# A change to a kernel

A Trainium2 kernel in Tile. Each change is traced through the code before it is run; then its result is given, and at the end why.

## The inputs

From the reference program:

~~~python
D_MODEL = 1024
BATCH = 1
SEQ = 512
DEPTH = 2
N_META = 16
CHUNK = 64
PAD = CHUNK - N_META
CONV_K = 4
RET_HEADS = 4
RET_DK = D_MODEL // 8
RET_DV = D_MODEL // 4
RET_QK = RET_HEADS * RET_DK
RET_VW = RET_HEADS * RET_DV
ROPE_BASE = 10000.0
GDN_HEADS = 4
GDN_DK = D_MODEL // 8
GDN_DV = D_MODEL // 4
GDN_QK = GDN_HEADS * GDN_DK
GDN_VW = GDN_HEADS * GDN_DV
AB_SIZES = (RET_QK, RET_QK, RET_VW, RET_VW, GDN_QK, GDN_QK, GDN_VW, GDN_HEADS, GDN_HEADS, GDN_VW)
AB_IN = 2 * RET_QK + 2 * RET_VW + 2 * GDN_QK + 2 * GDN_VW + 2 * GDN_HEADS
AB_OUT = RET_VW + GDN_VW
SSD_DINNER = 2 * D_MODEL
SSD_HEADDIM = 64
SSD_HEADS = SSD_DINNER // SSD_HEADDIM
SSD_GROUPS = 4
SSD_HPG = SSD_HEADS // SSD_GROUPS
SSD_DSTATE = 128
SSD_GN = SSD_GROUPS * SSD_DSTATE
SSD_CONV_CH = SSD_DINNER + 2 * SSD_GN
SSD_IN = SSD_DINNER + SSD_CONV_CH + SSD_HEADS
D_FF = 4 * D_MODEL
DN_ALPHA = (2 * DEPTH) ** 0.25
DN_BETA = (8 * DEPTH) ** -0.25
N_AB = (DEPTH + 1) // 2
N_C = DEPTH // 2
~~~

The reference program's inputs, by name, type and shape:

~~~text
x: float32 [1, 512, 1024]
meta_tokens: float32 [16, 1024]
ab_w_in: float32 [1, 1024, 6152]
ab_ret_gn_w: float32 [1, 1024]
ab_conv_q: float32 [1, 4, 512]
ab_conv_k: float32 [1, 4, 512]
ab_conv_v: float32 [1, 4, 1024]
ab_A_log: float32 [1, 4]
ab_dt_bias: float32 [1, 4]
ab_gdn_norm_w: float32 [1, 256]
ab_w_out: float32 [1, 2048, 1024]
c_w_in: float32 [1, 1024, 5152]
c_conv_w: float32 [1, 4, 3072]
c_conv_b: float32 [1, 3072]
c_A_log: float32 [1, 32]
c_dt_bias: float32 [1, 32]
c_D: float32 [1, 32]
c_norm_w: float32 [1, 2048]
c_w_out: float32 [1, 2048, 1024]
mlp_w1: float32 [2, 1024, 4096]
mlp_w2: float32 [2, 4096, 1024]
ln1_w: float32 [2, 1024]
ln1_b: float32 [2, 1024]
ln2_w: float32 [2, 1024]
ln2_b: float32 [2, 1024]
~~~

## The kernel

This version passes the check below. Parts that the changes do not touch are left out, as marked.

~~~python
import math
from contextlib import ExitStack
import numpy as np
import concourse.bacc as bacc
import concourse.bass as bass
import concourse.tile as tile
from concourse import mybir
from concourse._compat import with_exitstack
from concourse.bass_utils import run_bass_kernel_spmd
F32 = mybir.dt.float32
F32R = mybir.dt.float32r
AF = mybir.ActivationFunctionType
ALU = mybir.AluOpType
ADD, SUB, MUL, MIN, MAX, POW = ALU.add, ALU.subtract, ALU.mult, ALU.min, ALU.max, ALU.pow
P = 128
D = 1024
SEQ = 512
NMETA = 16
L = SEQ + NMETA
KT = D // P
FF = 4 * D
WARM = 3
ORDERED = {mybir.EngineType.DVE, mybir.EngineType.Activation, mybir.EngineType.Pool}
DN_ALPHA = 4.0 ** 0.25
LN_EPS = 1e-5
GN_EPS = 1e-5
RMS_EPS = 1e-6
QS = 128.0 ** -0.5
GAMMA = [1.0 - 2.0 ** (-5 - i) for i in range(4)]
HALF0 = ((0, 272), (272, 256))
HALF0N = (272, 256)
CH = ((0, 16), (16, 128), (144, 128), (272, 128), (400, 128))
PP_LN = 0
PP_GCONV = 48
PP_SCONV = PP_GCONV + 64
PP_SBIAS = PP_SCONV + 96
PP_GN = PP_SBIAS + 24
PP_GDN = PP_GN + 8
PP_CN = PP_GDN + 2
PP_D = PP_CN + 16
PP_COLS = PP_D + 16
HALVED = (PP_GCONV, PP_CN + 16)
C_ID, C_TRIU, C_LS, C_M32, C_ONE = [i * P for i in range(5)]
C_V = 5 * P
C_COLS = C_V + 5
R_D, R_Q, R_K, R_COS, R_SIN = 0, 512, 1024, 1032, 1032 + L
R_COLS = 1032 + 2 * L
@with_exitstack
def trunk(ctx: ExitStack, tc: tile.TileContext, a, out):
    nc = tc.nc
    V, G, S, T, SY = nc.vector, nc.gpsimd, nc.scalar, nc.tensor, nc.sync
    sb = ctx.enter_context(tc.tile_pool(name="sb", bufs=1))
    ps = ctx.enter_context(tc.tile_pool(name="ps", bufs=1, space=bass.MemoryType.PSUM))
    dr = ctx.enter_context(tc.tile_pool(name="dr", bufs=1, space=bass.MemoryType.DRAM))
    count = [0]
    def nm(p):
        count[0] += 1
        return f"{p}{count[0]}"
    NBUF = {"s": 40, "m": 24, "n": 40, "row": 3}
    def tl(tag, cols, dt=F32, part=P):
        return sb.tile([part, cols], dt, tag=tag, bufs=NBUF[tag], name=nm(tag))
    def one(name, cols, part=P, dt=F32):
        return sb.tile([part, cols], dt, tag=name, bufs=1, name=name)
    def pm(cols, part=P):
        return ps.tile([part, cols], F32, tag="mm", bufs=3, name=nm("pmm"))
    def px(cols, part=P):
        return ps.tile([part, cols], F32, tag="mx", bufs=5, name=nm("pmx"))
    def bc(ap, n):
        return ap.unsqueeze(2).to_broadcast([ap.shape[0], ap.shape[1], n])
    def bm(ap, n):
        return ap.unsqueeze(1).to_broadcast([ap.shape[0], n, ap.shape[1]])
    def g3(ap, k):
        return ap.rearrange("p (c t) -> p c t", c=k)
    tasks = []
    def spawn(gen):
        tasks.append(gen)
        return gen
    def advance(gen):
        try:
            next(gen)
            return True
        except StopIteration:
            tasks.remove(gen)
            return False
    def tick():
        for gen in list(tasks):
            if gen in tasks:
                advance(gen)
    def drain():
        while tasks:
            tick()
    def wait(cond):
        while not cond():
            yield
    def until(cond):
        while not cond():
            tick()
    cst = one("cst", C_COLS)
    pp = one("pp", PP_COLS)
    rbc = one("rbc", 104)
    cr = sb.tile([P, R_COLS], F32, tag="cr", bufs=1, name="cr")
    ident = cst[:, C_ID:C_ID + P]
    triu = cst[:, C_TRIU:C_TRIU + P]
    ls = cst[:, C_LS:C_LS + P]
    m32 = cst[:, C_M32:C_M32 + P]
    ones = cst[:, C_ONE:C_ONE + P]
    neg5 = one("neg5", 8)
    V.memset(neg5, -0.5)
    def pause(n):
        for _ in range(n):
            yield
    def rsq(dst, src, scale, eps, n, part=P):
        t = tl("n", n, part=part)
        V.tensor_scalar(t, src, scale, eps, op0=MUL, op1=ADD)
        G.tensor_tensor(dst, t, neg5[0:part, 0:n], op=POW)
        return t
    def split(dst_hi, dst_lo, src):
        S.copy(dst_hi, src)
        V.tensor_tensor(dst_lo, src, dst_hi.bitcast(F32), op=SUB)
    def wtile(dt=F32R):
        return sb.tile([P, 1024], dt, tag="w", bufs=12, name=nm("w"))
    def fetch(src, n=1024):
        raw = wtile(F32)
        SY.dma_start(raw[:, :n], src)
        return raw
    def halve(raw, n=1024):
        hi, lo = wtile(), wtile()
        split(hi[:, :n], lo[:, :n], raw[:, :n])
        return [(hi[:, i:i + 512], lo[:, i:i + 512]) for i in range(0, n, 512)]
    def wload(src, n=1024, raw=None):
        return halve(fetch(src, n) if raw is None else raw, n)
    def mm3(o, w, x, first, last):
        T.matmul(o, w[0], x[0], start=first, stop=False)
        T.matmul(o, w[0], x[1], start=False, stop=False)
        T.matmul(o, w[1], x[0], start=False, stop=last)
    def product(o, blks, xs, m=P, k0=0, k1=None, every=8):
        per = 512 // P if m == P else 8
        n = len(xs)
        for k in range(k0, k1 or n):
            hi, lo = blks[k // per]
            c = (k % per) * m
            mm3(o, (hi[:, c:c + m], lo[:, c:c + m]), xs[k], k == 0, k == n - 1)
            if k % every == every - 1 and k < n - 1:
                tick()
    def phase(tiles, rhs, evac, ns, head=0, tail=0, ready=None):
        def both(blks, key):
            o = pm(512)
            product(o, blks, rhs[2], every=4)
            for hf in range(2):
                evac(key, hf, o[:, hf * 256:hf * 256 + 256])
            tick()
        def run(hf, blks, key, m=P):
            o = pm(ns[hf], part=m)
            product(o, blks, rhs[hf], m=m)
            evac(key, hf, o)
            tick()
        n = len(tiles)
        for i0, i1 in [(0, head)] + [(i, i + 1) for i in range(head, n - tail)] + [(n - tail, n)]:
            held = []
            for srcs, *key in tiles[i0:i1]:
                held.append(([b for s in srcs for b in (s if isinstance(s, list) else s() if callable(s) else wload(s))], *key))
                if len(rhs) > 2 and head <= i0 < n - tail:
                    both(*held.pop())
                    continue
                if ready is not None and i0 == 0:
                    until(lambda: ready(0))
                run(0, *held[-1])
            if ready is not None and i0 == 0:
                until(lambda: ready(1))
            for args in held:
                run(1, *args)
    def jobs(lst, rhs, ns, **kw):
        phase(lst, rhs, lambda ev, hf, o: ev(hf, o), ns, **kw)
    def htile():
        return [sb.tile([P, L], F32R, tag=f"h{kind}", bufs=8, name=nm(f"h{kind}")) for kind in "hl"]
    def parts(pair, spans):
        return [tuple(x[:, o:o + n] for x in pair) for o, n in spans]
    zeros = tl("m", 272)
    G.memset(zeros, 0.0)
    warm = px(256)
    for i in range(WARM):
        T.matmul(warm, zeros[:, 0:P], zeros[:, 0:256], start=True, stop=True)
    hx = [htile() for _ in range(KT)]
    h = [[parts(x, [span])[0] for x in hx] for span in HALF0]
    raw_h, raw_w = [], [fetch(a["wg"], 64)]
    for hf, (o, n) in enumerate(HALF0):
        for k in range(KT):
            raw = tl("m", n)
            SY.dma_start(raw, a["xT"][k * P:(k + 1) * P, o:o + n])
            raw_h.append((hf, n, raw))
            if hf == 0 and k == 3:
                raw_w.append(fetch(a["w0"][0]))
    for t, n in ((cst, "cst"), (rbc, "rb"), (pp, "pp")):
        SY.dma_start(t, a[n])
    first_w = [wload(None, 64, raw=raw_w[0])]
    for i, (hf, n, raw) in enumerate(raw_h):
        split(*h[hf][i % KT], raw)
        if i == KT - 1:
            first_w.append(wload(None, raw=raw_w[1]))
    V.tensor_scalar(pp[:, HALVED[0]:HALVED[1]], pp[:, HALVED[0]:HALVED[1]], 0.5, None, op0=MUL)
    def layernorm(r, ns, hf, go, apply, together=False):
        n = ns[hf]
        blocks = [(0, 16), (16, 128), (144, 128)] if n == 272 else [(0, 128), (128, 128)]
        early = 6 if len(blocks) == 2 else 4
        pts, sts = [[] for _ in blocks], [tl("n", 24) for _ in blocks]
        def sums(i, m0, m1):
            (off, bn), pt, st = blocks[i], pts[i], sts[i]
            for m in range(m0, m1):
                if m % 4 == 0:
                    pt.append(px(512))
                T.transpose(pt[m // 4][:bn, (m % 4) * P:(m % 4 + 1) * P], r[m][:, off:off + bn], ident)
            for q in range(m0 // 2, m1 // 2):
                V.bn_stats(st[:bn, q * 6:(q + 1) * 6], pt[q // 2][:bn, q % 2 * 256:q % 2 * 256 + 256])
        yield from wait(lambda: len(r) >= early and go())
        for i in range(len(blocks)):
            sums(i, 0, early)
        yield from wait(lambda: len(r) == KT)
        if together:
            with tc.manual_schedule(engines=ORDERED):
                pend = []
                for i, (off, bn) in enumerate(blocks):
                    sums(i, early, KT)
                    mv, rstd, nm = tl("n", 2), tl("n", 1), tl("n", 1)
                    V.bn_aggr(mv, g3(sts[i], 4))
                    rsq(rstd, mv[:, 1:2], 1.0, LN_EPS, 1)
                    V.tensor_scalar(nm, mv[:, 0:1], -1.0, None, op0=MUL)
                    pend.append((off, pts[i], mv[:, 0:1], nm, rstd))
                apply(pend)
            return
        pend = []
        for i, (off, bn) in enumerate(blocks):
            sums(i, early, KT)
            mv = tl("n", 2)
            V.bn_aggr(mv[:bn], g3(sts[i], 4)[:bn])
            rstd = tl("n", 1)
            rsq(rstd[:bn], mv[:bn, 1:2], 1.0, LN_EPS, 1, part=bn)
            if pend:
                apply(*pend.pop())
            pend.append((off, bn, pts[i], mv[:bn, 0:1], rstd[:bn, 0:1]))
            if off == 16:
                yield from pause(2)
        apply(*pend[0])
    def shift(mean, rstd, bn):
        nb = tl("n", 1)
        V.scalar_tensor_tensor(nb[:bn], mean, -1.0, rstd, op0=MUL, op1=MUL)
        return nb[:bn]
    def norm_after(r, ns, wcol, bcol):
        res, pairs = [[], []], []
        if ns[0] + ns[1] == 512:
            res.append([])
        def task(hf):
            n, norm = ns[hf], []
            def apply(off, bn, pt, mean, rstd):
                row = tl("row", 1024)
                t2 = [row[:, j * 512:(j + 1) * 512] for j in range(2)]
                S.activation(t2[1][:bn], pt[1][:bn, :], AF.Identity, bias=shift(mean, rstd, bn), scale=rstd)
                V.tensor_scalar(t2[0][:bn], pt[0][:bn, :], mean, rstd, op0=SUB, op1=MUL)
                norm.append((off, bn, t2))
            yield from layernorm(r[hf], ns, hf, lambda: hf == 0 or len(res[0]) == KT, apply)
            yield
            for m in range(KT):
                pf = px(n)
                for off, bn, t2 in norm:
                    T.transpose(pf[:, off:off + bn], t2[m // 4][:bn, (m % 4) * P:(m % 4 + 1) * P], ident[:bn, :bn])
                if hf == 0:
                    pairs.append(htile())
                    if len(res) > 2:
                        res[2] += parts(pairs[m], [(0, 512)])
                hi, lo = parts(pairs[m], [(hf * ns[0], n)])[0]
                w, b = pp[:, wcol + m:wcol + m + 1], pp[:, bcol + m:bcol + m + 1]
                S.activation(hi, pf, AF.Identity, bias=b, scale=w)
                t = r[hf][m]
                V.tensor_scalar(t, pf, w, b, op0=MUL, op1=ADD)
                (V if m % 4 == 3 else G).tensor_tensor(lo, t, hi.bitcast(F32), op=SUB)
                res[hf].append((hi, lo))
        for hf in range(2):
            spawn(task(hf))
        return res, pairs, lambda hf: len(res[hf]) == KT
    def residual(hx, offs, ns, early=()):
        r, pre = [{}, {}], [{}, {}]
        for m in early:
            for hf in range(2):
                n, off = ns[hf], offs[hf]
                hi, lo = hx[hf][m]
                t = tl("m", n)
                V.tensor_scalar(t, hi[:, off:off + n].bitcast(F32), DN_ALPHA, None, op0=MUL)
                V.scalar_tensor_tensor(t, lo[:, off:off + n].bitcast(F32), DN_ALPHA, t, op0=MUL, op1=ADD)
                pre[hf][m] = t
        def evac(m, hf, o, last=True):
            n, off = ns[hf], offs[hf]
            if m in pre[hf]:
                t = pre[hf][m]
                V.tensor_tensor(t, t, o, op=ADD)
            else:
                hi, lo = hx[hf][m]
                t = pre[hf][m] = tl("m", n)
                V.scalar_tensor_tensor(t, hi[:, off:off + n].bitcast(F32), DN_ALPHA, o, op0=MUL, op1=ADD)
                V.scalar_tensor_tensor(t, lo[:, off:off + n].bitcast(F32), DN_ALPHA, t, op0=MUL, op1=ADD)
            if last:
                r[hf][m] = t
        return r, evac
    def accumulate(h):
        r, seen = [{}, {}], set()
        def evac(m, hf, o, last=True):
            t = h[hf][m]
            if (m, hf) in seen:
                V.tensor_tensor(t, t, o, op=ADD)
            else:
                V.scalar_tensor_tensor(t, t, DN_ALPHA, o, op0=MUL, op1=ADD)
                seen.add((m, hf))
            if last:
                r[hf][m] = t
        return r, evac
    def combos(h, ns, nh, go, get):
        def quarter(k, c):
            a, b = h[0][k], h[1][k]
            if c == 0:
                return [(0, nh, a[:, 0:nh])]
            cut = ns[0] - nh
            return ([(0, cut, a[:, nh:ns[0]])] if cut else []) + [(cut, nh, b)]
        def diff(out, x, y):
            if not isinstance(y, list):
                y = [(0, nh, y)]
            for o, e, ap in x:
                for o2, e2, ap2 in y:
                    lo, hi = max(o, o2), min(e, e2)
                    if lo < hi:
                        V.tensor_tensor(out[:, lo:hi], ap[:, lo - o:hi - o], ap2[:, lo - o2:hi - o2], op=SUB)
# ... lines 329 to 340 left out
    def mlp(l, hx, h, ns, ready, evac0, pairs, final=None):
        w1, w2 = a["mw1"], a["mw2"]
        nh = (ns[0] + ns[1]) // 2
        NG, GF = 8, 4
        tt = [[None] * 4 for _ in range(4)]
        B = []
        def get(j, k, x):
            hl = tl("s", 2 * nh, F32R)
            split(hl[:, 0:nh], hl[:, nh:2 * nh], x)
            tt[j][k] = hl[:, 0:nh], hl[:, nh:2 * nh]
        def half(k, i):
            return tuple(x[:, i * nh:(i + 1) * nh] for x in pairs[k])
# ... lines 353 to 372 left out
        def second_src(c, m):
            return w2[l, c // 2, m][:, c % 2 * 512:c % 2 * 512 + 512]
        class Unit:
            def __init__(self, c, i, evac):
                self.src = [w1[l, c * GF + i], w1[l, c * GF + i + 2]]
                self.keys, self.evac, self.ops = (i, i + 2), evac, {}
                self.gen = self.prepare()
            def prepare(self):
                t1, t2, x = fetch(self.src[0]), wtile(F32), wtile(F32)
                SY.dma_start(x[:, 0:512], self.src[1][:, 0:512])
                SY.dma_start(t2[:, 512:1024], self.src[1][:, 512:1024])
                a11, a12, s1, a22, s3, s2 = [y[:, i:i + 512] for y in (t1, t2, x) for i in (0, 512)]
                a21 = s3
                yield
                def sp(x):
                    hi, lo = tl("s", 512, F32R), tl("s", 512, F32R)
                    split(hi, lo, x)
                    return hi, lo
# ... lines 391 to 411 left out
                def prod(o, w, b, first, last):
                    w = self.ops[w]
                    for k in range(4):
                        c = slice(k * P, (k + 1) * P)
                        for i, (x, y) in enumerate(((0, 0), (0, 1), (1, 0))):
                            T.matmul(o, w[x][:, c], B[b][k][y], start=first and k == i == 0,
                                     stop=last and k == 3 and i == 2, skip_group_check=True)
# ... lines 419 to 442 left out
        class Four:
            def __init__(self, c, u, m0):
                self.c, self.u, self.m0, self.blks = c, u, m0, []
                self.gen = self.prepare()
            def prepare(self):
                raws = []
                for j in (0, 2):
                    raw = wtile(F32)
                    for i in range(2):
                        SY.dma_start(raw[:, i * 512:i * 512 + 512], second_src(self.c, self.m0 + j + i))
                    raws.append(raw)
                yield
                for raw in raws:
                    self.blks += halve(raw)
                    yield
# ... lines 458 to 473 left out
            def __init__(self):
                self.blks, self.gen = [], self.prepare()
            def prepare(self):
                raws = [fetch(a["w2n"][k * P:(k + 1) * P, :]) for k in range(GF)]
                yield
                for raw in raws:
                    self.blks.append(halve(raw))
                    yield
        groups = [group() for _ in range(NG)]
        def unit(c, i):
            return Unit(c, i, lambda f, hf, o: groups[c][1](f, hf, o, nh))
        def four(c, i):
            return Four(c, groups[c][0], 4 * i)
        stages = [unit(1, 1), four(0, 0), four(0, 1)]
        for c in range(2, NG):
            stages += [unit(c, 0), four(c - 1, 0), unit(c, 1), four(c - 1, 1)]
        last = [four(NG - 1, 0), four(NG - 1, 1)] if final is None else [Rows()]
        gens = [st.gen for st in stages + last]
        spawn(combos(h, ns, nh, lambda: ready(1), get))
        phase([([w1[l, f]], f) for f in range(GF)], hx, groups[0][1], ns, head=3, ready=ready)
        spawn(gens[0])
        phase([([w1[l, GF + f]], f) for f in (0, 2)], hx, groups[1][1], ns)
        until(lambda: "s4" in stages[0].ops and all(x is not None for y in tt for x in y))
        B += [[half(k, 0) for k in range(4)], [half(k, 0) for k in range(4, 8)],
              [half(k, 1) for k in range(4, 8)], tt[3], tt[0], tt[1], tt[2]]
        next(gens[1])
        for i, st in enumerate(stages):
            if i + 2 < len(gens):
                next(gens[i + 2])
            def adv():
                next(gens[i + 1], None)
                tick()
            st.run(adv)
            for _ in gens[i + 1]:
                pass
        for _ in gens[-1]:
            pass
        if final is not None:
            final(groups[-1][0][2], last[0].blks, h)
            return
        blks = last[0].blks + last[1].blks
        phase([([[blks[m]]], m) for m in range(KT)], groups[-1][0], evac0, ns, tail=4)
    def conv_evac(cin, hf, o):
        off, n = HALF0[hf]
        S.copy(cin[:, 3 + off:3 + off + n], o)
    def conv_silu(cin, wc, bcol):
        acc, th = tl("s", L), tl("s", L)
        w = [pp[:, wc + k:wc + k + 1] for k in range(4)]
        S.activation(acc, cin[:, 0:L], AF.Identity, bias=0.0 if bcol is None else pp[:, bcol:bcol + 1], scale=w[0])
        for k in range(1, 4):
            V.scalar_tensor_tensor(acc, cin[:, k:k + L], w[k], acc, op0=MUL, op1=ADD)
        S.activation(th, acc, AF.Tanh)
        f = tl("s", L)
        V.scalar_tensor_tensor(f, th, 1.0, acc, op0=ADD, op1=MUL)
        return f
    def conv_job(src, wc, bcol, done):
        cin = tl("s", L + 3)
        G.memset(cin[:, 0:3], 0.0)
        def evac(hf, o):
            conv_evac(cin, hf, o)
            if hf == 1:
                done(conv_silu(cin, wc, bcol))
        return [src], evac
    def conv_tile(*args):
        jobs([conv_job(*args)], h, HALF0N)
    def softplus(x, n):
        t = [tl("m", n) for i in range(4)]
        V.tensor_scalar(t[0], x, -1.0, None, op0=MUL)
        V.tensor_tensor(t[0], x, t[0], op=MIN)
        S.activation(t[1], t[0], AF.Exp)
        V.tensor_scalar(t[0], t[1], 2.0, None, op0=ADD)
        V.reciprocal(t[0], t[0])
        V.tensor_tensor(t[1], t[1], t[0], op=MUL)
        V.tensor_tensor(t[2], t[1], t[1], op=MUL)
        V.tensor_scalar(t[3], t[2], 1.0 / 17.0, None, op0=MUL)
        for c in (15, 13, 11, 9, 7, 5, 3):
            V.scalar_tensor_tensor(t[3], t[3], 1.0 / c, t[2], op0=ADD, op1=MUL)
        V.scalar_tensor_tensor(t[3], t[3], 1.0, t[1], op0=ADD, op1=MUL)
        V.tensor_scalar(t[0], x, 0.0, None, op0=MAX)
        V.scalar_tensor_tensor(t[0], t[3], 2.0, t[0], op0=MUL, op1=ADD)
        return t[0]
    def gate_job(src, width, task):
        fm = tl("s", L, part=width)
        def evac(hf, o):
            off, n = HALF0[hf]
            S.copy(fm[:, off:off + n], o)
            if hf == 1:
                spawn(task(fm))
        return [src], evac, width
    def gate_task(fm, width):
        pt = px(5 * width)
        tm = tl("m", 5 * width)
        V.memset(tm[:, 0:width], 0.0)
        for c, (off, n) in enumerate(CH):
            T.transpose(pt[:n, c * width:(c + 1) * width], fm[:, off:off + n], ident[:width, :width])
        S.copy(tm[:16, 0:width], pt[:16, 0:width])
        S.copy(tm[:, width:], pt[:, width:5 * width])
        return g3(tm, 5)
    def decay(dt_in, bias, alog, nh):
        n = 5 * nh
        x = tl("m", n)
        V.tensor_tensor(g3(x, 5), dt_in, bm(bias, 5), op=ADD)
        sp = softplus(x, n)
        ae = tl("m", nh)
        S.activation(ae, alog, AF.Exp)
        g = tl("m", n)
        V.scalar_tensor_tensor(g3(g, 5), g3(sp, 5), -1.0, bm(ae, 5), op0=MUL, op1=MUL)
        V.tensor_tensor(g3(g, 5), g3(g, 5), bc(cst[:, C_V:C_V + 5], nh), op=MUL)
        yield from pause(3)
        pt = px(3 * n)
        for i, w in enumerate((triu, ls, ones)):
            T.matmul(pt[:, i * n:(i + 1) * n], w, g, start=True, stop=True)
        ex = tl("s", 3 * n)
        S.activation(ex, pt, AF.Exp)
        return sp, g, pt, ex
    gd = {}
    def gdn_scalars(fm):
        yield
        gat = gate_task(fm, 8)
        beta = g3(one("beta", 20), 5)
        S.activation(beta, gat[:, :, 4:8], AF.Exp, scale=-1.0)
        V.tensor_scalar(beta, beta, 1.0, None, op0=ADD)
        V.reciprocal(beta, beta)
        _, gg, _, gex = yield from decay(gat[:, :, 0:4], rbc[:, 0:4], rbc[:, 4:8], 4)
        gexv = gex.rearrange("p (i c t) -> p i c t", i=3, c=5)
        negc = g3(one("negc", 20), 5)
        V.tensor_scalar(negc, gexv[:, 0], -1.0, None, op0=MUL)
        gd.update(beta=beta, gg=g3(gg, 5), egc=gexv[:, 0], esuf=gexv[:, 1], etot=gexv[:, 2], negc=negc)
    da, dt_ = [dr.tile([17, 129, P], F32, tag=f"d{n}", bufs=1, name=f"d{n}") for n in "at"]
    def zero_fill():
        yield from pause(8)
        zero = tl("row", 731)
        G.memset(zero, 0.0)
        SY.dma_start(da[16, 0:P, :], zero[:, 0:P])
        flat = dt_.rearrange("c s t -> (c s t)").rearrange("(i p f) -> i p f", p=P, f=731)
        for i in range(3):
            yield from pause(5)
            SY.dma_start(flat[i], zero)
    def diag(d):
        v = d[:, :, :]
        return bass.AP(v.tensor, v.offset, [[32 * P + 32, 68], [P, 32], [1, 32]])
    def body(d, hd):
        return d[4 * hd:4 * hd + 4, 0:P, :].rearrange("c s t -> s c t")
    def first(d, hd):
        return d[16, 32 * hd:32 * hd + 16, 32 * hd:32 * hd + 16]
    kF, qF, Em, E0, AT, U, br2, rinv = [[None] * 4 for _ in range(8)]
    U0, A0, rq = [[None] * 4 for _ in range(3)]
    def gdn_keys(hd):
        yield
        yield from wait(lambda: "negc" in gd)
        f, gg, beta = kF[hd], gd["gg"], gd["beta"]
        lg = tl("s", 512)
        G.tensor_tensor(g3(lg, 4), bm(ls, 4), bc(gg[:, 1:5, hd], P), op=MUL)
        lg0 = tl("n", 16)
        V.tensor_scalar(lg0[:16], ls[:16, 0:16], gg[:16, 0, hd:hd + 1], None, op0=MUL)
        yield from pause(2)
        pe = px(512)
        for c in range(4):
            T.matmul(pe[:, c * P:(c + 1) * P], lg[:, c * P:(c + 1) * P], triu, start=True, stop=True)
        e = tl("s", 512)
        S.activation(e, pe, AF.Exp)
        p0 = px(32, part=16)
        T.matmul(p0[:, 0:16], lg0[:16], triu[:16, 0:16], start=True, stop=True)
        T.matmul(p0[:, 16:32], f[:, 0:16], f[:, 0:16], start=True, stop=True)
        e0 = one(f"e0{hd}", 16, part=16)
        S.activation(e0, p0[:, 0:16], AF.Exp)
        V.tensor_tensor(e0, e0, triu[:16, 0:16], op=MUL)
        pk = px(512)
        ss = tl("n", 5)
        V.memset(ss, 1.0)
        junk = tl("m", P)
        V.scalar_tensor_tensor(junk[:16, 0:16], p0[:, 16:32], 1.0, ident[:16, 0:16], op0=MUL, op1=MUL,
                               accum_out=ss[:16, 0:1])
        for c in range(4):
            o = CH[c + 1][0]
            T.matmul(pk[:, c * P:(c + 1) * P], f[:, o:o + P], f[:, o:o + P], start=True, stop=True)
        for c in range(4):
            V.scalar_tensor_tensor(junk, pk[:, c * P:(c + 1) * P], 1.0, ident, op0=MUL, op1=MUL,
                                   accum_out=ss[:, c + 1:c + 2])
        rk = tl("n", 5)
        sse = rsq(rk, ss, 1.0, 1e-6, 5)
        G.tensor_tensor(g3(e, 4), g3(e, 4), bm(triu, 4), op=MUL)
        yield from pause(2)
        yield
        rinv[hd] = one(f"rinv{hd}", 5)
        V.tensor_tensor(rinv[hd], rk, sse, op=MUL)
        b = one(f"br2{hd}", 5)
        V.tensor_tensor(b, rk, rk, op=MUL)
        V.tensor_tensor(b, b, beta[:, :, hd], op=MUL)
        at = tl("s", 512)
        at0 = tl("n", 16, part=16)
        V.scalar_tensor_tensor(at0, p0[:, 16:32], b[:16, 0:1], e0, op0=MUL, op1=MUL)
        for c in range(4):
            V.scalar_tensor_tensor(at[:, c * P:(c + 1) * P], pk[:, c * P:(c + 1) * P], b[:, c + 1:c + 2],
                                   e[:, c * P:(c + 1) * P], op0=MUL, op1=MUL)
        SY.dma_start(body(da, hd), g3(at, 4))
        SY.dma_start(first(da, hd), at0)
        Em[hd], E0[hd], AT[hd], br2[hd] = e, e0, at, b
    def gdn_base():
        yield from wait(lambda: all(x is not None for x in AT))
        n = 32
        bt, tb = [tl("row", n * n, part=68) for _ in range(2)]
        SY.dma_start(bt, diag(da))
        V.memset(tb, 0.0)
        V.memset(tb[:, 0:n * n:n + 1], 1.0)
        tb3 = g3(tb, n)
        tmp = tl("m", 256, part=68)
        yield from pause(3)
        for j in range(n - 1):
            k = n - 1 - j
            t3 = tmp[:, 0:k * (j + 1)].rearrange("p (i c) -> p i c", i=k)
            col = bt[:, j * n + j + 1:(j + 1) * n]
            V.tensor_tensor(t3, bc(col, j + 1), bm(tb3[:, j, 0:j + 1], k), op=MUL)
            V.tensor_tensor(tb3[:, j + 1:n, 0:j + 1], tb3[:, j + 1:n, 0:j + 1], t3, op=SUB)
            if j % 2 == 1:
                yield
        yield from pause(6)
        SY.dma_start(diag(dt_), tb)
        yield from pause(2)
        tms = [tl("row", 1024) for _ in range(2)]
        for hd in range(4):
            spawn(gdn_merge(hd, tms[hd // 2][:, hd % 2 * 512:hd % 2 * 512 + 512]))
    def gdn_merge(hd, Tm):
        SY.dma_start(g3(Tm, 4), body(dt_, hd))
        t0 = tl("n", 32, part=32)
        SY.dma_start(t0, dt_[16, 32 * hd:32 * hd + 32, 32 * hd:32 * hd + 32])
        um = tl("s", 512)
        V.transpose(um, Tm)
        u0 = one(f"u0{hd}", 32, part=32)
        V.transpose(u0, t0)
        yield from pause(2)
        at = AT[hd]
        ao = tl("s", 512)
        G.tensor_tensor(g3(ao, 4), g3(at, 4), bm(m32, 4), op=MUL)
        yield from pause(6)
        p1 = px(512)
        for c in range(4):
            s = slice(c * P, (c + 1) * P)
            T.matmul(p1[:, s], ao[:, s], Tm[:, s], start=True, stop=True)
        X = tl("s", 512)
        S.copy(X, p1)
        yield
        p3 = px(512)
        for c in range(4):
            s = slice(c * P, (c + 1) * P)
            T.matmul(p3[:, s], X[:, s], um[:, s], start=True, stop=True)
        V.tensor_tensor(um, um, p3, op=SUB)
        yield
        p4 = px(256, part=64)
        for c in range(4):
            T.transpose(p4[:, c * 64:(c + 1) * 64], um[0:64, c * P:c * P + 64], ident[0:64, 0:64])
        t11 = tl("m", 256, part=64)
        S.copy(t11, p4)
        yield from pause(2)
        p5 = px(256)
        for c in range(4):
            s = slice(c * 64, (c + 1) * 64)
            T.matmul(p5[64:P, s], at[0:64, c * P + 64:(c + 1) * P], t11[:, s], start=True, stop=True)
        x2 = tl("m", 256)
        V.tensor_copy(x2[64:P], p5[64:P])
        yield from pause(3)
        p6 = px(256, part=64)
        for c in range(4):
            s = slice(c * 64, (c + 1) * 64)
            T.matmul(p6[:, s], x2[64:P, s], um[64:P, c * P + 64:(c + 1) * P], start=True, stop=True)
        S.mul(g3(um, 4)[0:64, :, 64:P], g3(p6, 4), -1.0)
        U[hd], U0[hd] = um, u0[0:16, 0:16]
    def gdn_queries(hd):
        yield from pause(6)
        yield from wait(lambda: AT[hd] is not None)
        f, k = qF[hd], kF[hd]
        ss = tl("n", 5)
        V.memset(ss, 1.0)
        junk = tl("m", P)
        p0 = px(P + 16, part=16)
        T.transpose(p0[:, 0:P], f[:, 0:16], ident)
        T.matmul(p0[:, P:P + 16], k[:, 0:16], f[:, 0:16], start=True, stop=True)
        S.activation(junk[:16], p0[:, 0:P], AF.Square, accum_out=ss[:16, 0:1])
        V.tensor_tensor(E0[hd], E0[hd], p0[:, P:P + 16], op=MUL)
        pt = px(512)
        for c in range(4):
            T.transpose(pt[:, c * P:(c + 1) * P], f[:, CH[c + 1][0]:CH[c + 1][0] + P], ident)
        for c in range(4):
            S.activation(junk, pt[:, c * P:(c + 1) * P], AF.Square, accum_out=ss[:, c + 1:c + 2])
        pq = px(512)
        for c in range(4):
            o = CH[c + 1][0]
            T.matmul(pq[:, c * P:(c + 1) * P], k[:, o:o + P], f[:, o:o + P], start=True, stop=True)
        V.tensor_tensor(Em[hd], Em[hd], pq, op=MUL)
        q = one(f"rq{hd}", 10)
        rsq(q[:, 0:5], ss, 1.0, 1e-6, 5)
        yield from pause(9)
        V.tensor_scalar(q[:, 0:5], q[:, 0:5], QS, None, op0=MUL)
        V.scalar_tensor_tensor(q[:, 5:10], q[:, 0:5], 1.0 / 256.0, q[:, 0:5], op0=MUL, op1=MUL)
        rq[hd], A0[hd] = q, E0[hd]
    def put_fm(ot, n, off, oF):
        pf = px(256)
        for j in range(2):
            T.transpose(pf[:, j * P:j * P + n], ot[:n, j * P:(j + 1) * P], ident[:n, :n])
        S.copy(oF[0][:, off:off + n], pf[:, 0:n])
        V.tensor_copy(oF[1][:, off:off + n], pf[:, P:P + n])
    def gdn_values(hd, vF):
        esuf, egc, etot, negc = gd["esuf"], gd["egc"], gd["etot"], gd["negc"]
        kf, qf, e = kF[hd], qF[hd], Em[hd]
        yield from pause(2)
        vr0 = tl("m", 256)
        pv = px(256)
        for j in range(2):
            T.transpose(pv[:16, j * P:(j + 1) * P], vF[j][:, 0:16], ident)
        V.tensor_scalar(vr0[:16], pv[:16], rinv[hd][:16, 0:1], None, op0=MUL)
        vr = [vr0]
        for c2 in range(2):
            pv = px(512)
            t = tl("s", 512)
            for c in (2 * c2 + 1, 2 * c2 + 2):
                o = (c + 1) % 2 * 256
                for j in range(2):
                    T.transpose(pv[:, o + j * P:o + (j + 1) * P], vF[j][:, CH[c][0]:CH[c][0] + P], ident)
            for c in (2 * c2 + 1, 2 * c2 + 2):
                o = (c + 1) % 2 * 256
                S.mul(t[:, o:o + 256], pv[:, o:o + 256], rinv[hd][:, c:c + 1])
                vr.append(t[:, o:o + 256])
        yield from wait(lambda: U[hd] is not None and A0[hd] is not None)
        um = U[hd]
        outs = [tl("s", L), tl("s", L)]
        St = done = None
        for c, (off, n) in enumerate(CH):
            if c < 4:
                pt = px(P)
                T.transpose(pt[:n], kf[:, off:off + n], ident)
                kd = tl("m", P)
                V.tensor_scalar(kd[:n], pt[:n], esuf[:n, c, hd:hd + 1], None, op0=MUL)
            if St is None:
                rhs = vr[0]
            else:
                pa = px(512)
                T.matmul(pa[:, 0:256], kf[:, off:off + n], St, start=True, stop=True)
                T.matmul(pa[:, 256:512], qf[:, off:off + n], St, start=True, stop=True)
                rhs = tl("m", 256)
                V.scalar_tensor_tensor(rhs, pa[:, 0:256], negc[:, c, hd:hd + 1], vr[c], op0=MUL, op1=ADD)
                qs = tl("m", 256)
                S.mul(qs, pa[:, 256:512], egc[:, c, hd:hd + 1])
            if done is not None:
                t, dn, doff, dc = done
                V.tensor_scalar(t[:dn], t[:dn], sc[:dn], rq[hd][:dn, dc:dc + 1], op0=MUL, op1=MUL)
            yield
            pz = px(256)
            T.matmul(pz[:n], U0[hd] if c == 0 else um[:, (c - 1) * P:c * P], rhs[:n], start=True, stop=True)
            w = tl("m", 256)
            S.mul(w[:n], pz[:n], br2[hd][:n, c:c + 1])
            if done is not None:
                put_fm(*done[:3], outs)
            yield from pause(2)
            if c < 4:
                pd = px(256)
                T.matmul(pd, kd[:n], w[:n], start=True, stop=True)
                Sn = tl("m", 256)
                if St is None:
                    V.tensor_copy(Sn, pd)
                else:
                    V.scalar_tensor_tensor(Sn, St, etot[:, c, hd:hd + 1], pd, op0=MUL, op1=ADD)
            po = px(256)
            T.matmul(po[:n], A0[hd] if c == 0 else e[:, (c - 1) * P:c * P], w[:n], start=True, stop=True)
            ot = tl("m", 256)
            if St is None:
                V.tensor_copy(ot[:n], po[:n])
            else:
                V.tensor_tensor(ot, po, qs, op=ADD)
            so, sc = tl("n", 1), tl("n", 1)
            S.activation(w[:n], ot[:n], AF.Square, accum_out=so[:n])
            V.tensor_scalar(so[:n], so[:n], rq[hd][:n, 5 + c:6 + c], RMS_EPS, op0=MUL, op1=ADD)
            G.tensor_tensor(sc[:n], so[:n], neg5[:n, 0:1], op=POW)
            done = (ot, n, off, c)
            St = Sn
            yield
        V.tensor_scalar(ot, ot, sc, rq[hd][:, 4:5], op0=MUL, op1=MUL)
        yield from pause(4)
        put_fm(*done[:3], outs)
        oF[8 + 2 * hd:10 + 2 * hd] = outs
    dtab, qdec, kdec = cr[:, R_D:R_D + 512], cr[:, R_Q:R_Q + 512], cr[:, R_K:R_K + 8]
    cosT, sinT = cr[:, R_COS:R_COS + L], cr[:, R_SIN:R_SIN + L]
    def rope_tile(block, done):
        m1, m2 = tl("s", L), tl("s", L)
        def evac(_, hf, o):
            off, n = HALF0[hf]
            V.tensor_tensor(m1[:, off:off + n], o, cosT[:, off:off + n], op=MUL)
            V.tensor_tensor(m2[:, off:off + n], o, sinT[:, off:off + n], op=MUL)
            if hf == 1:
                f = tl("s", L)
                V.tensor_tensor(f[0:64], m1[0:64], m2[64:128], op=ADD)
                V.tensor_tensor(f[64:128], m1[64:128], m2[0:64], op=ADD)
                done(f)
        phase([([block], 0)], h, evac, (272, 256))
    def plain_tile(block, done):
        f = tl("s", L)
        def evac(_, hf, o):
            off, n = HALF0[hf]
            S.copy(f[:, off:off + n], o)
            if hf == 1:
                done(f)
        phase([([block], 0)], h, evac, (272, 256))
    def ret_head(hd, kF, qF, vF):
        yield from pause(2)
        qdF = tl("s", L)
        qd = qdec[:, hd * P:(hd + 1) * P]
        G.tensor_tensor(qdF[:, 0:16], qF[:, 0:16], qd[:, 0:16], op=MUL)
        G.tensor_tensor(g3(qdF[:, 16:L], 4), g3(qF[:, 16:L], 4), bm(qd, 4), op=MUL)
        dh = dtab[:, hd * P:(hd + 1) * P]
        pq = px(512)
        for c in range(4):
            o = CH[c + 1][0]
            T.matmul(pq[:, c * P:(c + 1) * P], kF[:, o:o + P], qF[:, o:o + P], start=True, stop=True)
        att = tl("s", 512)
        V.tensor_tensor(g3(att, 4), g3(pq, 4), bm(dh, 4), op=MUL)
        p0 = px(16, part=16)
        T.matmul(p0, kF[:, 0:16], qF[:, 0:16], start=True, stop=True)
        a0 = tl("n", 16, part=16)
        V.tensor_tensor(a0, p0, dh[:16, 0:16], op=MUL)
# ... lines 892 to 906 left out
        def finish(po, mv, rs, n, off):
            ot = tl("m", 256)
            V.tensor_scalar(ot[:n], po[:n], mv[:n, 0:1], rs[:n], op0=SUB, op1=MUL)
            return ot, n, off
# ... lines 911 to 949 left out
    def key_job(hd, src):
        def done(f):
            kF[hd] = f
            spawn(gdn_keys(hd))
        return conv_job(src, gcv[hd], None, done)
# ... lines 955 to 957 left out
    for hd in range(4):
        def done(f, hd=hd):
            qF[hd] = f
            spawn(gdn_queries(hd))
        conv_tile(a["w0"][4 + hd], gcv[4 + hd], None, done)
    SY.dma_start(cr, a["cstr"])
    for hd in range(4):
        got = []
# ... lines 966 to 978 left out
        S.activation(th, o, AF.Tanh, scale=0.5)
# ... lines 980 to 999 left out
    lnf = sb.tile([P, 2048], F32, tag="cr", bufs=1, name="lnf")
    SY.dma_start(lnf, a["lnf"].unsqueeze(0).to_broadcast([P, 2048]))
    sd = {}
    def ssd_scalars(fm):
# ... lines 1004 to 1017 left out
        for i in range(2):
            rows = tl("s", 512, part=32)
            S.activation(rows, pr, AF.Exp) if i else S.copy(rows, pr)
            d = dr.tile([32, 512], F32, tag=f"rd{i}", bufs=1, name=f"rd{i}")
            SY.dma_start(d, rows)
            rd.append(d[:, :])
        sd.update(sdt=sdt, gc=gc, dx2=g3(dx2, 5), esuf=sexv[:, 1], etot=sexv[:, 2], rd=rd)
    def hb(ap):
        return bc(ap, 64)
    def ssd_group(g, f, ys):
# ... lines 1028 to 1031 left out
        def loads(c):
            rw = tl("row", 1024)
            SY.dma_start(g3(rw, 8), bass.AP(rd[0].tensor, rd[0].offset + 8 * g * 512 + (c - 1) * P,
                                            [[0, P], [512, 8], [1, P]]))
            gx = tl("s", 512)
            for i in range(2):
                SY.dma_start(g3(gx[64 * i:64 * i + 64], 4),
                             bass.AP(rd[1].tensor, rd[1].offset + (8 * g + i) * 512 + (c - 1) * P,
                                     [[0, 64], [1024, 4], [1, P]]))
            return rw, gx
        def decays(c, rw):
            for i in range(8):
                col = c * 32 + 8 * g + i
                S.activation(rw[:, i * P:(i + 1) * P], rw[:, i * P:(i + 1) * P], AF.Relu,
                             bias=gc[:, col:col + 1], scale=-1.0)
            S.activation(rw, rw, AF.Exp, scale=-1.0)
# ... lines 1048 to 1128 left out
    def z_tiles(blocks):
        zt = [None] * 4
        def evac(j, hf, o):
            if hf == 0:
                zt[j] = tl("s", 512)
            z = zt[j][:, hf * 256:hf * 256 + 256]
            th = tl("m", 256)
            S.activation(th, o, AF.Tanh, scale=0.5)
            V.scalar_tensor_tensor(z, th, 1.0, o, op0=ADD, op1=MUL)
        hz = [[parts(x, [span])[0] for x in hx] for span in ((16, 256), (272, 256), (16, 512))]
        phase([([b], j) for j, b in enumerate(blocks)], hz, evac, ns1)
        return zt
# ... lines 1141 to 1147 left out
        def scale(pt, y, sc):
            S.mul(y, pt, sc)
            yt.append(y)
# ... lines 1151 to 1179 left out
    def z_of(g):
        spawn(gated_rms(g, ysd[g], z_tiles([a["w1"][10 * g + 6 + i] for i in range(4)])))
    for g in range(4):
        f = []
        def conv_args(i):
            return a["w1"][10 * g + i], PP_SCONV + 4 * (6 * g + i), PP_SBIAS + 6 * g + i, f.append
# ... lines 1186 to 1215 left out
    def final(u, blks, r):
        w, b = [lnf[:, j:j + 512] for j in (0, 512)], [lnf[:, j:j + 512] for j in (1024, 1536)]
        def store(t, c0, c1, x, queue=SY):
            queue.dma_start(out[t * P:(t + 1) * P, c0:c1], x)
        def sums(t):
# ... lines 1221 to 1264 left out
def _tiles(w, cols):
    k = w.shape[0]
    w = w[:, cols].reshape(k // P, P, -1, P)
    return np.ascontiguousarray(w.transpose(2, 1, 0, 3)).reshape(-1, P, k)
def _r(a, b):
    return list(range(a, b))
# ... lines 1271 to 1302 left out
    def cols128(v):
        return v.reshape(-1, P).T
    def conv(wc):
        k, n = wc.shape
        return wc.reshape(k, n // P, P).transpose(2, 1, 0).reshape(P, -1)
# ... lines 1308 to 1318 left out
def constants():
# ... lines 1320 to 1326 left out
    gam = np.array(GAMMA)
    dt = np.concatenate([np.where(r <= c, g ** (c - r).clip(0) * QS, 0.0) for g in gam], 1)
    qd = np.concatenate([np.broadcast_to(g ** (c + 1.0) * QS, (P, P)) for g in gam], 1)
    kd = np.concatenate([g ** (127.0 - r) for g in gam] + [np.where(r < 16, g ** (15.0 - r), 0.0) for g in gam], 1)
# ... lines 1331 to 1334 left out
    sin = np.concatenate([np.sin(ang), -np.sin(ang)], 0)
    cr = np.concatenate([dt, qd, kd, cos, sin], 1).astype(np.float32)
    return {"cst": cst, "cstr": cr}
def kernel(**inputs):
# ... lines 1339 to 1341 left out
    for n, v in o.items():
        v = np.ascontiguousarray(v)
        arrays[f"in_{n}"] = v
        args[n] = nc.dram_tensor(f"in_{n}", v.shape, mybir.dt.from_np(v.dtype), kind="ExternalInput").ap()
    out = nc.dram_tensor("out_0", (SEQ, D), F32, kind="ExternalOutput").ap()
    with tile.TileContext(nc) as tc:
        trunk(tc, args, out)
    res = run_bass_kernel_spmd(nc, [arrays], core_ids=[0])
    return res.results[0]["out_0"].reshape(1, SEQ, D)
~~~

## The check

Each version is built for the chip and then run in the instruction-level simulator with its race detector on. The run must end, and the outputs must be finite and agree with the reference within bounds. A version can fail by a data race, a semaphore race, a deadlock, NaN or inf, wrong values, a read of memory that it has not written, or a refusal by the build. The simulator fills memory that was never written with NaN and refuses most reads of bytes that still belong to an earlier tile. Tile gives a tile its slot at its first write; tiles of one tag take their slots in the order in which the code first writes them, while other ready work may be reordered; a deadlock over slots is found when the kernel is built.

## Change 1, to the kernel above

~~~diff
--- before.py
+++ after.py
@@ -118,7 +118,7 @@
         S.copy(dst_hi, src)
         V.tensor_tensor(dst_lo, src, dst_hi.bitcast(F32), op=SUB)
     def wtile(dt=F32R):
-        return sb.tile([P, 1024], dt, tag="w", bufs=12, name=nm("w"))
+        return sb.tile([P, 1024], dt, tag="w", bufs=14, name=nm("w"))
     def fetch(src, n=1024):
         raw = wtile(F32)
         SY.dma_start(raw[:, :n], src)
~~~

### Trace

1. The diff has one hunk, in `wtile`: `bufs=12` becomes `bufs=14` for tag "w" of pool `sb`. The shape stays `[P, 1024]`, 4 bytes per element. No PSUM bank, index, semaphore call or DRAM tensor is altered. What changes is the number of slots of one SBUF tag.

2. First, ordering. Do two more slots remove a wait that something relied on? Every reader of a "w" tile, such as `split(hi[:, :n], lo[:, :n], raw[:, :n])` in `halve`, reads under the name under which it was written. With 12 slots, the 13th tile first written takes the slot of a released earlier one; with 14, the 15th does. Releases depend on all accessors of a tile, so the only waits that go are slot waits, and data dependencies stay. Fewer slot waits cannot close a cycle that 12 slots left open. This place is clear of races and deadlock.

3. Next, space. One "w" slot is 1024 × 4 = 4096 bytes per partition. Twelve slots are 49152 bytes, fourteen are 57344, so the growth is 8192 bytes. Does this fit beside the rest of `sb`? All the tags live in one pool that stays open for the whole kernel, so their slots add up.

4. The large shared tags, with the widest printed tile of each, in bytes per partition:
   - "s": `cin = tl("s", L + 3)` is 531 columns, since L = 528. That is 2124 bytes × 40 = 84960.
   - "m": `zeros = tl("m", 272)` is 1088 × 24 = 26112.
   - "n": `t0 = tl("n", 32, part=32)` is 128 × 40 = 5120. Fewer partitions still reserve those columns everywhere.
   - "row": `tl("row", 1024)` is 4096 × 3 = 12288.
   - "hh" and "hl": `[P, L]` is 2112 bytes × 8 × 2 = 33792.
   - "w" after the change: 57344.
   
   The running sum is 84960 + 26112 = 111072, then 116192, 128480, 162272 and 219616.

5. The single tiles:
   - `cst`: C_COLS = 5 × 128 + 5 = 645, so 2580 bytes; the sum is 222196.
   - `pp`: the offsets run 48, 112, 208, 232, 240, 242, 258, and PP_COLS = 274, so 1096 bytes; the sum is 223292.
   - `rbc`: 104 columns, 416 bytes; 223708.
   - `cr`: R_COLS = 1032 + 1056 = 2088, so 8352 bytes; 232060. `lnf` shares tag "cr" at 8192 bytes and adds nothing.
   - `neg5` 32, `beta` and `negc` 80 each, four `e0` at 64, four `rinv` and four `br2` at 20, four `u0` at 128, four `rq` at 40: 32 + 160 + 256 + 160 + 512 + 160 = 1280. The sum is 233340.

6. The limit: the Trainium skill's SBUF page gives 224 KiB active per partition on trn2, which is 229376 bytes, and about 208 KiB (212992) once descriptor scratch is reserved. Before the change the same sum is 233340 − 8192 = 225148. That is above 212992 although that version builds, so the budget in force must be larger than the page's usable figure. The count of a passing kernel agrees only with a budget near the full 229376; the printed DMAs are issued from `SY`, which needs no software descriptor ring, though whether that is why is not established.

7. Against even the full 229376, the new sum is 3964 bytes over without any padding. With slots rounded up to 32 bytes, "s" gains 20 × 40 = 800 more, and `cst`, `pp` and the small tiles gain a few hundred. Left-out lines can add tags or widen tiles, never shrink a slot, because a tag is sized to its widest tile.

8. Could the total be overstated by lifetimes? `sb` is entered through `ctx.enter_context` and closes only when `trunk` ends. "cr" is the only printed place where two differently named large tiles share a tag, and it was counted once. Tags "e0", "rinv" and the like total 1280 bytes; dropping them all still leaves 232060, which is over the limit.

9. Left out in part: `combos`, `constants`, `evac_gate`, `evac_u`, `final`, `gated_rms`, `group`, `kernel`, `layout`, `prepare`, `ret_head`, `run`, `ssd_group`, `ssd_scalars` and `sums`. None is needed for the sum.

10. Weighing: ordering and values are unharmed, but the printed tags alone ask for at least 233340 bytes per partition where the chip has 229376. That is certain on every schedule and is met while SBUF is being allocated, before anything runs. The forecast is a refusal by the build for lack of SBUF space.

Verdict before the run: the build refuses it (chance of passing: 3 in 100).

### Result

The version was refused by the build.

~~~text
ValueError: Not enough space for pool "sb" with 228.90625 kb per partition, max_allocated=0 in MemoryType.SB. There was 222.8740234375 kb per partition left
  Pool allocated at kernel.py:52
  line 1348, in kernel: trunk(tc, args, out)
~~~

## Trying a fix

Steps 7 and 10 found this: the 234400 bytes (228.90625 kb) of "sb" are their sum after 32-byte rounding, against 222.8740234375 kb left. A repair must save 6177 bytes; pooling "row" with the equally wide "w" needs 15 slots instead of 17, without starving other tags.

~~~diff
--- before.py
+++ after.py
@@ -57,7 +57,7 @@
         count[0] += 1
         return f"{p}{count[0]}"
-    NBUF = {"s": 40, "m": 24, "n": 40, "row": 3}
+    NBUF = {"s": 40, "m": 24, "n": 40, "row": 15}
     def tl(tag, cols, dt=F32, part=P):
-        return sb.tile([part, cols], dt, tag=tag, bufs=NBUF[tag], name=nm(tag))
+        return sb.tile([part, cols], dt, tag="w" if tag == "row" else tag, bufs=NBUF[tag], name=nm(tag))
     def one(name, cols, part=P, dt=F32):
         return sb.tile([part, cols], dt, tag=name, bufs=1, name=name)
@@ -119,5 +119,5 @@
         V.tensor_tensor(dst_lo, src, dst_hi.bitcast(F32), op=SUB)
     def wtile(dt=F32R):
-        return sb.tile([P, 1024], dt, tag="w", bufs=14, name=nm("w"))
+        return sb.tile([P, 1024], dt, tag="w", bufs=NBUF["row"], name=nm("w"))
     def fetch(src, n=1024):
         raw = wtile(F32)
~~~

The pool falls to 226208 bytes, 2015 under the limit. Weights can hold 14 slots whenever at most one row tile is live. The new risk is a slot deadlock, because first writes of rows and weights now share one order. Fifteen slots cover the former 12 plus 3, so program order fits if neither tag exceeded its own count; left-out prefetches could break that. A pass is likely. Chance of passing: 80 in 100.

The patched version passed the check.

The run confirms that the build accepts the pooled tag and that its order of first writes does not deadlock; the patched version was not run on a chip. The patch cures the fault. It gives up the separate slots of "row": weights keep 14 only while at most one row tile is live, and 12 beside three. Another place, not run, is "s", where three fewer slots would free 6432 bytes.

## Why change 1 failed

The rule is that a pool must fit in the bytes left; it comes from the message. The Trainium skill's SBUF page gives 224 KiB active and about 208 KiB usable; the message's budget lies between, so the 208 figure did not apply here. Before the change only 2015 spare bytes protected the kernel, less than one more slot of "w".

On a chip. The build refuses this version, so no program exists and nothing reaches a chip.

The trace in hindsight. The forecast was right. Step 8 is worded too widely: tags such as "s" and "row" are also shared by differently named large tiles, and "cr" is only the one-slot case; step 4 counts those tags as slots times the widest tile, so the sum stands. Steps 4 to 7 decided it. Step 6 inferred a budget near 229376 from the passing kernel; the message gives 228223, 1153 bytes less. Step 7's padding recounts to 800 for "s" plus 260 for the rest. The exact match with the message also settles step 9: the left-out lines add nothing to the pool. Step 6 left open why the budget exceeds 212992, and the results do not explain it. The trace named no second fault, and the run of the patched version showed none.

To carry over. When a change makes an SBUF pool larger, by more `bufs`, a wider tile or a new tag, add up every tag of the pool as slots times its widest tile, each slot rounded up to 32 bytes, and compare the sum with the bytes left. Where the passing kernel already exceeds a quoted usable size, test the sum against the full partition size as well: a sum above it cannot fit, while a sum just below it may still be refused.
